# A change to a kernel

A Trainium2 kernel in Tile. Each change is traced through the code before it is run; then its result is given, and at the end why.

## The inputs

From the reference program:

~~~python
D_MODEL = 1024
BATCH = 1
SEQ = 1024
DEPTH = 2
RET_HEADS = 4
RET_HEAD_DIM = 128
RET_CHUNK = 128
DSA_HEADS = 8
DSA_HEAD_DIM = 64
DSA_PATTERNS = ((128, 1), (512, 4), (2048, 16))
DSA_BLOCK = 128
T5_BUCKETS = 32
T5_MAX_DIST = 2048
MLSTM_HEADS = 4
MLSTM_HEAD_DIM = 256
MLSTM_CHUNK = 128
MLSTM_CONV = 4
D_FF = 2816
FFN_CONV = 3
LN_EPS = 1e-5
DEEPNORM_ALPHA = (2.0 * DEPTH) ** 0.25
DEEPNORM_BETA = (8.0 * DEPTH) ** -0.25
N_EVEN = (DEPTH + 1) // 2
N_ODD = DEPTH // 2
RET_W = RET_HEADS * RET_HEAD_DIM
DSA_W = DSA_HEADS * DSA_HEAD_DIM
MIX_W_EVEN = RET_W + DSA_W
EVEN_IN = 4 * RET_W + 3 * DSA_W
EVEN_SPLITS = (RET_W, 2 * RET_W, 3 * RET_W, 4 * RET_W, 4 * RET_W + DSA_W, 4 * RET_W + 2 * DSA_W)
MLSTM_W = MLSTM_HEADS * MLSTM_HEAD_DIM
ODD_IN = 4 * MLSTM_W + 2 * MLSTM_HEADS
ODD_SPLITS = (2 * MLSTM_W, 3 * MLSTM_W, 4 * MLSTM_W)
kernel_name = "hybrid_retention_dilated_mlstm_deepnorm"
_drawn_inputs = setup_inputs
def setup_inputs(seed: int = 0) -> dict:
    key = jax.random.key(seed)
    ks = jax.random.split(key, 16)
    f32 = jnp.float32
    def nrm(k, shape, scale):
        return jax.random.normal(k, shape, f32) * scale
    d_in = D_MODEL ** -0.5
    x = nrm(ks[0], (BATCH, SEQ, D_MODEL), 1.0)
    even_scale = np.ones(EVEN_IN, np.float32)
    even_scale[2 * RET_W:3 * RET_W] = DEEPNORM_BETA
    even_scale[4 * RET_W + 2 * DSA_W:] = DEEPNORM_BETA
    even_w_in = nrm(ks[1], (N_EVEN, D_MODEL, EVEN_IN), d_in) * jnp.asarray(even_scale)
    even_w_out = nrm(ks[2], (N_EVEN, MIX_W_EVEN, D_MODEL), MIX_W_EVEN ** -0.5 * DEEPNORM_BETA)
    rel_bias = nrm(ks[3], (T5_BUCKETS, DSA_HEADS), 0.5)
    odd_scale = np.ones(ODD_IN, np.float32)
    odd_scale[2 * MLSTM_W:3 * MLSTM_W] = DEEPNORM_BETA
    odd_w_in = nrm(ks[4], (N_ODD, D_MODEL, ODD_IN), d_in) * jnp.asarray(odd_scale)
    i_bias = nrm(ks[5], (N_ODD, MLSTM_HEADS), 0.1)
    f_bias = jnp.linspace(3.0, 6.0, MLSTM_HEADS, dtype=f32) + nrm(ks[6], (N_ODD, MLSTM_HEADS), 0.1)
    odd_gate_b = jnp.concatenate([i_bias, f_bias], axis=-1)
    odd_conv_w = nrm(ks[7], (N_ODD, MLSTM_CONV, 2 * MLSTM_W), MLSTM_CONV ** -0.5)
    odd_w_out = nrm(ks[8], (N_ODD, MLSTM_W, D_MODEL), MLSTM_W ** -0.5 * DEEPNORM_BETA)
    ffn_w_up = nrm(ks[9], (DEPTH, D_MODEL, 2 * D_FF), d_in * DEEPNORM_BETA)
    ffn_conv_w = nrm(ks[10], (DEPTH, FFN_CONV, D_FF), FFN_CONV ** -0.5)
    ffn_conv_b = nrm(ks[11], (DEPTH, D_FF), 0.02)
    ffn_w_down = nrm(ks[12], (DEPTH, D_FF, D_MODEL), D_FF ** -0.5 * DEEPNORM_BETA)
    ln_g = 1.0 + nrm(ks[13], (DEPTH, 2, D_MODEL), 0.02)
    ln_b = nrm(ks[14], (DEPTH, 2, D_MODEL), 0.02)
    return {"x": x, "even_w_in": even_w_in, "even_w_out": even_w_out, "rel_bias": rel_bias, "odd_w_in": odd_w_in, "odd_gate_b": odd_gate_b, "odd_conv_w": odd_conv_w, "odd_w_out": odd_w_out, "ffn_w_up": ffn_w_up, "ffn_conv_w": ffn_conv_w, "ffn_conv_b": ffn_conv_b, "ffn_w_down": ffn_w_down, "ln_g": ln_g, "ln_b": ln_b}
def setup_inputs(seed=0):
    import zlib
    import numpy as np
    out = dict(_drawn_inputs(seed))
    spreads = {}
    factors = {'rel_bias': 7.818, 'odd_conv_w': 42.984, 'ffn_conv_b': 8.0, 'odd_w_out': 2.743}
    for name, (base, spread) in spreads.items():
        noise = np.random.default_rng([zlib.crc32(name.encode()), seed]).standard_normal(out[name].shape)
        drawn = base * np.exp(spread * noise) if base else spread * noise
        out[name] = __import__('jax').numpy.asarray(drawn.astype(out[name].dtype))
    for name, factor in factors.items():
        out[name] = (out[name] * factor).astype(out[name].dtype)
    return out
~~~

## The kernel

This version passes the check below. Parts that the changes do not touch are left out, as marked.

~~~python
import math
from contextlib import ExitStack, contextmanager
import numpy as np
import concourse.bass as bass
import concourse.tile as tile
from concourse import mybir
from concourse.masks import make_identity
F32 = mybir.dt.float32
F32R = mybir.dt.float32r
AF = mybir.ActivationFunctionType
ALU = mybir.AluOpType
PSUM = bass.MemoryType.PSUM
DRAM = bass.MemoryType.DRAM
P = 128
S = 1024
D = 1024
NT = S // P
KT = D // P
HALF = 512
DEPTH = 2
RET_HEADS = 4
DSA_HEADS = 8
ML_HEADS = 4
ML_DIM = 256
# ... lines 25 to 29 left out
VLEN = S + P - 1
GROUP = 3
LAG = 2
def shape_tables():
# ... lines 34 to 38 left out
    ctab = np.concatenate([cos, cos], 0)
    stab = np.concatenate([-sin, sin], 0)
# ... lines 41 to 46 left out
    qw = np.exp(lg[:, None] * (idx + 1)[None, :]).astype(f32)
    qw = np.broadcast_to(qw.reshape(1, -1), (P, RET_HEADS * P))
# ... lines 49 to 54 left out
    ret = np.concatenate([ctab, stab, dec, qw, kw], 1).astype(f32)
# ... lines 56 to 64 left out
    onehot[bucket, np.arange(VLEN)] = (times > 0).astype(f32)
    nlog = np.where(times > 0, -np.log(np.maximum(times, 1)), BIG).astype(f32)
    nlog = np.broadcast_to(nlog, (DSA_HEADS, VLEN))
    return {
# ... lines 69 to 74 stand in the diff
        pool = lambda name, **kw: ctx.enter_context(tc.tile_pool(name=name, **kw))
        self.const = pool("const", bufs=1)
        self.opp = pool("opp", bufs=1)
# ... lines 78 to 84 stand in the diff
        make_identity(nc, self.ident)
        self.half = self.const.tile([P, 1], F32, name="half")
        nc.gpsimd.memset(self.half, -0.5)
# ... lines 88 to 98 stand in the diff
    def split(self, raw, shape, tag, pool=None):
        nc, pool = self.nc, pool or self.wp
        hi = pool.tile(shape, F32R, name=f"{tag}h", tag=f"{tag}h")
        lo = pool.tile(shape, F32R, name=f"{tag}l", tag=f"{tag}l")
        nc.scalar.copy(out=hi, in_=raw)
        nc.vector.tensor_sub(out=lo, in0=raw, in1=hi)
        return hi, lo
    def split_slab(self, raw):
        return [self.split(raw[:, 4 * b:4 * b + 4, :], [P, 4, P], "w") for b in range(2)]
    def cols(self, w, c0):
        raw = self.rawp.tile([P, KT, P], F32, name="raw", tag="raw")
        self.nc.sync.dma_start(out=raw, in_=w[:, c0:c0 + P].rearrange("(k p) c -> p k c", p=P))
        return self.split_slab(raw)
    def project(self, slab, name="pj"):
        nc = self.nc
        ps = self.pj.tile([P, S], F32, name=name, tag="pj")
        for h in range(2):
            c = slice(h * HALF, (h + 1) * HALF)
# ... lines 117 to 122 stand in the diff
        for k in range(4):
            nc.tensor.matmul(ps, lhsT=ah[:, k, :], rhs=bh[:, k, :], start=start and k == 0, stop=False)
            nc.tensor.matmul(ps, lhsT=ah[:, k, :], rhs=bl[:, k, :], start=False, stop=False)
            nc.tensor.matmul(ps, lhsT=al[:, k, :], rhs=bh[:, k, :], start=False, stop=stop and k == 3)
    def to_operand(self, xt, t):
        nc = self.nc
        c = slice(t * P, (t + 1) * P)
        for g in range(2):
            ps = self.pst("xT")
            for j in range(4):
                k = 4 * g + j
                nc.tensor.transpose(out=ps[:, j * P:(j + 1) * P], in_=xt[:, k * P:(k + 1) * P], identity=self.ident)
            v = ps.rearrange("p (j c) -> p j c", c=P)
            nc.scalar.copy(out=self.op_hi[:, 4 * g:4 * g + 4, c], in_=v)
# ... lines 137 to 143 stand in the diff
        nc.tensor.transpose(out=ps[:, 0:n], in_=rows[0:n, :], identity=self.ident[0:n, 0:n])
        out = self.const.tile([P, n], F32, name=name)
        nc.vector.tensor_copy(out=out, in_=ps[:, 0:n])
        return out
    def rstd(self, var, n):
        nc = self.nc
        ve = self.small.tile([P, n], F32, name="ve", tag=f"ve{n}")
        nc.vector.tensor_scalar_add(out=ve, in0=var, scalar1=EPS)
        r = self.small.tile([P, n], F32, name="rs", tag=f"rs{n}")
        nc.gpsimd.tensor_tensor(out=r, in0=ve, in1=self.half.to_broadcast([P, n]), op=ALU.pow)
        return r
    def norm_tile(self, x, gb):
        nc = self.nc
        st = self.small.tile([P, 12], F32, name="st", tag="st")
        for h in range(2):
            nc.vector.bn_stats(out=st[:, 6 * h:6 * h + 6], in_=x[:, h * HALF:(h + 1) * HALF])
        mv = self.small.tile([P, 2], F32, name="mv", tag="mv")
# ... lines 161 to 164 left out
    def load_gb(self, pool, tag, g, b):
        out = []
        for ap in (g, b):
            t = pool.tile([P, D], F32, name="gb", tag=tag)
# ... lines 169 to 181 stand in the diff
            for dh in range(2):
                dc = slice(dh * HALF, (dh + 1) * HALF)
                w = []
                for kk in range(KT // 2):
                    raw = self.rawp.tile([P, 2, HALF], F32, name="raw", tag="raw")
                    nc.sync.dma_start(out=raw, in_=w_out[2 * kk * P:(2 * kk + 2) * P, dc].rearrange("(k p) c -> p k c", p=P))
                    w.append(self.split(raw, [P, 2, HALF], "d", dp))
                for t in range(NT):
                    tt = slice(t * P, (t + 1) * P)
                    if dh == 0:
# ... lines 192 to 203 stand in the diff
                        nc.sync.dma_start(out=x_after[tt, :], in_=xs[t])
                        if t >= LAG:
                            self.to_operand(xs[t - LAG], t - LAG)
            for t in range(NT - LAG, NT):
                self.to_operand(xs[t], t)
    def combine(self, cp, tp):
        nc = self.nc
        q = lambda kh, th: tuple(o[:, 4 * kh:4 * kh + 4, th * HALF:(th + 1) * HALF] for o in (self.op_hi, self.op_lo))
        b11, b21, b12, b22 = q(0, 0), q(1, 0), q(0, 1), q(1, 1)
# ... lines 213 to 221 stand in the diff
            v1, v, e = tmp("v1"), tmp("v"), tmp("e")
            eng.tensor_sub(out=v1, in0=at(b12, 0), in1=at(b11, 0))
            eng.tensor_sub(out=e, in0=at(b12, 1), in1=at(b11, 1))
            eng.tensor_add(out=v1, in0=v1, in1=e)
            put(t1, v1)
            eng.tensor_sub(out=v, in0=at(b22, 0), in1=v1)
            eng.tensor_add(out=v, in0=v, in1=at(b22, 1))
            put(t2, v)
            v3, e = tmp("v3"), tmp("e")
            eng.tensor_sub(out=v3, in0=at(b22, 0), in1=at(b12, 0))
            eng.tensor_sub(out=e, in0=at(b22, 1), in1=at(b12, 1))
            eng.tensor_add(out=v3, in0=v3, in1=e)
            put(t3, v3)
            eng.tensor_sub(out=v, in0=at(b21, 0), in1=v)
            eng.tensor_add(out=v, in0=v, in1=at(b21, 1))
            put(b12, v)
        return b11, b21, b22, t1, t2, t3, b12
    def pair_raw(self, w, c0):
        raws = []
        for b in range(2):
            raw = self.rawp.tile([P, 4, 2 * P], F32, name="raw", tag="raw")
            self.nc.sync.dma_start(out=raw, in_=w[4 * b * P:4 * (b + 1) * P, c0:c0 + 2 * P].rearrange("(k p) c -> p k c", p=P))
            raws.append(raw)
        return [[raws[b][:, :, a * P:(a + 1) * P] for b in range(2)] for a in range(2)]
# ... lines 246 to 258 stand in the diff
        b11, b21, b22, t1, t2, t3, nt4 = B
        A = self.pair_raw(w, c0)
        part = lambda v: self.split(v, [P, 4, P], "w")
        tmp = lambda n: tp.tile([P, 4, P], F32, name=n, tag="s")
        first, second = slice(0, HALF), slice(HALF, S)
        s1, s2, s3 = tmp("s1"), tmp("s2"), tmp("s3")
        nc.gpsimd.tensor_add(out=s1, in0=A[1][0], in1=A[1][1])
        nc.gpsimd.tensor_sub(out=s2, in0=s1, in1=A[0][0])
        nc.gpsimd.tensor_sub(out=s3, in0=A[0][0], in1=A[1][0])
        c1, u2, u3, u4 = (tp.tile([P, HALF], F32, name=n, tag="c") for n in ("c1", "u2", "u3", "u4"))
        def times(x, y):
            ps = self.pst("up")
            self.product(ps, part(x), y, True, True)
            return ps
        nc.scalar.copy(out=c1, in_=times(A[0][0], b11))
# ... lines 274 to 276 left out
        ps = times(s1, t1)
# ... lines 278 to 283 left out
    def ffn(self, layer, x_dram, w_up, conv_w, conv_b, w_down, gb_of, out):
        nc, tc = self.nc, self.tc
        par = self.row_table(
# ... lines 287 to 290 left out
        tile4 = lambda n: self.xp.tile([P, S], F32, name=n, tag="xs")
        with tc.tile_pool(name="comb", bufs=1) as cp, tc.tile_pool(name="tmp", bufs=3) as tp:
            B = None
            def pair(c0, out):
# ... lines 295 to 317 left out
        with tc.tile_pool(name="act", bufs=6) as ap, tc.tile_pool(name="gb", bufs=2) as gp:
# ... lines 319 to 321 left out
            xs = []
            for t in range(NT):
                xs.append(tile4("xs"))
                nc.sync.dma_start(out=xs[t], in_=x_dram[t * P:(t + 1) * P, :])
            for n in sizes:
# ... lines 327 to 330 left out
                    raw = self.rawp.tile([P, S], F32, name="raw", tag="raw")
                    nc.sync.dma_start(out=raw, in_=act[f])
                    acts.append(self.split(raw, [P, S], "a", ap))
                    raw = self.rawp.tile([P, D], F32, name="raw", tag="raw")
# ... lines 335 to 337 left out
                for t in range(NT):
                    tt = slice(t * P, (t + 1) * P)
                    for dh in range(2):
# ... lines 341 to 347 left out
                        if fs[0] == 0:
                            nc.vector.scalar_tensor_tensor(out=xs[t][:, dc], in0=xs[t][:, dc], scalar=ALPHA, in1=ps, op0=ALU.mult, op1=ALU.add)
                        else:
                            nc.vector.tensor_add(out=xs[t][:, dc], in0=xs[t][:, dc], in1=ps)
                    if last:
                        self.norm_tile(xs[t], gb)
                        nc.sync.dma_start(out=out[tt, :], in_=xs[t])
                        if layer + 1 < DEPTH and t >= LAG:
                            self.to_operand(xs[t - LAG], t - LAG)
                if last and layer + 1 < DEPTH:
                    for t in range(NT - LAG, NT):
                        self.to_operand(xs[t], t)
    def even_mixer(self, w_in, rel_bias, t_onehot, t_nlog, t_ret):
# ... lines 361 to 368 stand in the diff
                nc.scalar.dma_start(out=rb, in_=rel_bias)
                nc.scalar.dma_start(out=oh, in_=t_onehot)
                nc.scalar.dma_start(out=nl, in_=t_nlog)
                for c0 in range(0, VLEN, HALF):
                    n = min(HALF, VLEN - c0)
                    ps = self.pst("bias")
# ... lines 375 to 413 stand in the diff
            row = bass.AP(vd.tensor, vd.offset + (2 * pair + hh) * VLEN, [[1, P], [1, S]])
            nc.sync.dma_start(out=bt, in_=row)
            bias.append(bt)
        heads = (slice(0, 64), slice(64, P))
        probs, pts = {}, {}
        def logits(i):
            n = P * (i + 1)
            ps = [self.pj.tile([P, S], F32, name="s", tag="pj") for _ in heads]
            for c0 in range(0, n, HALF):
                m = min(HALF, n - c0)
                for hh, hp in enumerate(heads):
                    nc.tensor.matmul(ps[hh][:, c0:c0 + m], lhsT=qT[hp, i * P:(i + 1) * P], rhs=kT[hp, c0:c0 + m], start=True, stop=True)
            for hh in range(2):
                p = dp.tile([P, S], F32, name="p", tag="p", bufs=3)
                mn = self.small.tile([P, 1], F32, name="mn", tag="mn")
                nc.vector.tensor_tensor_reduce(
                    out=p[:, 0:n], in0=ps[hh][:, 0:n], in1=bias[hh][:, S - n:], op0=ALU.add, op1=ALU.min,
                    scale=1.0, scalar=3.0e38, accum_out=mn)
                den = self.small.tile([P, 1], F32, name="den", tag="den")
                nc.scalar.activation(out=p[:, 0:n], in_=p[:, 0:n], func=AF.Exp, scale=-1.0, bias=mn, accum_out=den)
                rd = self.small.tile([P, 1], F32, name="rd", tag="rd")
                nc.vector.reciprocal(out=rd, in_=den)
                nc.gpsimd.tensor_scalar_mul(out=p[:, 0:n], in0=p[:, 0:n], scalar1=rd)
                probs[i, hh] = p
# ... lines 438 to 451 stand in the diff
            ps = pts["o"][:, (i % 4) * P:(i % 4 + 1) * P]
            for j in range(i + 1):
                for hh, hp in enumerate(heads):
                    nc.tensor.matmul(ps[hp, :], lhsT=v[:, j, hp], rhs=pts[i, hh][:, j, :], start=j == 0, stop=j == i)
            if i % 4 == 3:
                nc.scalar.copy(out=c3(y[:, (i - 3) * P:(i + 1) * P]), in_=c3(pts["o"])[:, :, ::-1])
# ... lines 458 to 502 stand in the diff
                n = 4 * b + j
                nc.tensor.transpose(out=ps[:, j * P:(j + 1) * P], in_=kT[:, n * P:(n + 1) * P], identity=self.ident)
            nc.scalar.activation(out=kt, in_=c3(ps), func=AF.Copy, scale=kw)
            ps = self.pst("sr")
            for j in range(4):
                c = slice((4 * b + j) * P, (4 * b + j + 1) * P)
                nc.tensor.matmul(ps[:, j * P:(j + 1) * P], lhsT=kT[:, c], rhs=qT[:, c], start=True, stop=True)
            sT = rp.tile([P, 4, P], F32, name="sT", tag="sT", bufs=2)
            nc.vector.tensor_mul(out=sT, in0=c3(ps), in1=dec.unsqueeze(1).to_broadcast([P, 4, P]))
            kv = self.pst("kv")
# ... lines 513 to 518 stand in the diff
                c = slice(n * P, (n + 1) * P)
# ... lines 520 to 526 stand in the diff
                        nc.vector.tensor_copy(out=r, in_=kv[:, jc])
# ... lines 528 to 533 stand in the diff
                nc.vector.bn_stats(out=st[:, j, :], in_=yp[:, j * P:(j + 1) * P])
                nc.vector.bn_aggr(out=mv[:, j, :], in_=st[:, j, :])
            rs = self.rstd(mv[:, :, 1], 4)
            yn = rp.tile([P, 4, P], F32, name="yn", tag="yn", bufs=2)
            for j in range(4):
                nc.vector.tensor_scalar(out=yn[:, j, :], in0=yp[:, j * P:(j + 1) * P], scalar1=mv[:, j, 0:1], scalar2=rs[:, j:j + 1], op0=ALU.subtract, op1=ALU.mult)
# ... lines 540 to 548 stand in the diff
        tab = gp.tile([P, (1 + H) * P], F32, name="otab")
        nc.sync.dma_start(out=tab, in_=t_odd)
        raw = self.rawp.tile([P, KT, P], F32, name="raw", tag="raw")
        nc.gpsimd.memset(raw, 0.0)
        for r0, c0 in ((0, g0), (32, g0 + H)):
            nc.sync.dma_start(out=raw[:, :, r0:r0 + H], in_=w_in[:, c0:c0 + H].rearrange("(k p) c -> p k c", p=P))
        gbias = gp.tile([P, 1], F32, name="gbias")
        nc.sync.dma_start(out=gbias[0:H, :], in_=gate_b[0:H].unsqueeze(1))
# ... lines 557 to 563 stand in the diff
        nc.vector.tensor_scalar(out=f[mid], in0=ps[mid], scalar1=gbias[mid], scalar2=0.0, op0=ALU.add, op1=ALU.min)
# ... lines 565 to 571 stand in the diff
        nc.vector.tensor_tensor_scan(out=a[lo], data0=m[lo], data1=f[lo], initial=0.0, op0=ALU.mult, op1=ALU.add)
        G = row("G")
        nc.gpsimd.memset(G, 0.0)
        nc.vector.tensor_sub(out=G[lo], in0=li[lo], in1=a[lo])
        nc.vector.memset(m[lo], 0.0)
        nc.vector.tensor_copy(out=c3(m[lo])[:, 1:NT, 0:1], in_=c3(a[lo])[:, 0:NT - 1, P - 1:P])
        mx = gp.tile([P, S], F32, name="mx")
        nc.vector.tensor_tensor_scan(out=mx[lo], data0=m[lo], data1=G[lo], initial=0.0, op0=ALU.add, op1=ALU.max)
        mp = gp.tile([H, NT], F32, name="mp")
        nc.vector.memset(mp, 0.0)
        nc.vector.tensor_add(out=mp[:, 1:NT], in0=c3(mx[lo])[:, 0:NT - 1, P - 1], in1=c3(a[lo])[:, 0:NT - 1, P - 1])
        t = row("t")
# ... lines 584 to 593 left out
        gt = gp.tile([P, NT, 4, H], F32, name="gt")
        for t0 in range(0, NT, 4):
# ... lines 596 to 599 left out
        aold = gp.tile([P, H, NT], F32, name="aold")
        ps = self.pst("aold")
        for h in range(H):
            nc.tensor.matmul(ps[:, h * NT:(h + 1) * NT], lhsT=tab[0:H, (1 + h) * P:(2 + h) * P], rhs=last, start=True, stop=True)
        nc.vector.tensor_copy(out=aold, in_=ps[:, 0:H * NT].rearrange("p (h n) -> p h n", h=H))
        nc.vector.tensor_scalar_mul(out=mx[lo], in0=mx[lo], scalar1=-1.0)
        return tab, mx, gt, aold
    def conv_silu(self, ps, out, par, f, n, taps):
        nc = self.nc
        col = lambda k: par[:, k * n + f:k * n + f + 1]
# ... lines 610 to 612 left out
        nc.scalar.activation(out=out, in_=out, func=AF.Silu)
    def odd_mixer(self, w_in, gate_b, conv_w, t_odd):
        nc, tc = self.nc, self.tc
# ... lines 616 to 631 stand in the diff
                ps = self.project(self.cols(w_in, f * P), "qk")
# ... lines 633 to 653 stand in the diff
            ps = self.pst("mxb")
            nc.tensor.matmul(ps, lhsT=tab[0:H, (1 + h) * P:(2 + h) * P], rhs=mx[0:H, bc], start=True, stop=True)
            E = gp.tile([P, 4, P], F32, name="E", tag="E", bufs=1)
            nc.vector.tensor_tensor(out=E, in0=c3(ps), in1=tab[:, 0:P].unsqueeze(1).to_broadcast([P, 4, P]), op=ALU.add)
            for j in range(4):
                nc.scalar.activation(out=E[:, j, :], in_=E[:, j, :], func=AF.Exp, bias=gt[:, 4 * b + j, 0, h:h + 1])
            ps = self.pst("sm_")
            for j in range(4):
                c = slice((4 * b + j) * P, (4 * b + j + 1) * P)
                for d in range(2):
# ... lines 664 to 669 stand in the diff
                num = gp.tile([P, ML_DIM + 1], F32, name="num", tag="num", bufs=2)
                if n > 0:
                    pi = self.pst("inter")
                    for d in range(2):
                        nc.tensor.matmul(pi[:, 0:ML_DIM + 1], lhsT=qT[d][:, c], rhs=state[:, d, :], start=d == 0, stop=d == 1)
                    nc.scalar.activation(out=num, in_=pi[:, 0:ML_DIM + 1], func=AF.Copy, scale=gt[:, n, 1, h:h + 1])
                pn = self.pst("intra")
                nc.tensor.matmul(pn[:, 0:ML_DIM + 1], lhsT=E[:, j, :], rhs=v[:, n, :], start=True, stop=True)
                if n > 0:
                    nc.vector.tensor_add(out=num, in0=num, in1=pn[:, 0:ML_DIM + 1])
                else:
                    nc.vector.tensor_copy(out=num, in_=pn[:, 0:ML_DIM + 1])
# ... lines 682 to 688 left out
                if n < NT - 1:
                    ps = self.pst("ktm")
                    for d in range(2):
                        nc.tensor.transpose(out=ps[:, d * P:(d + 1) * P], in_=kT[d][:, c], identity=self.ident)
                    kt = gp.tile([P, ML_DIM], F32, name="ktm", tag="ktm", bufs=2)
                    nc.scalar.activation(out=kt, in_=ps[:, 0:ML_DIM], func=AF.Copy, scale=gt[:, n, 2, h:h + 1])
                    new = gp.tile([P, 2, ML_DIM + 1], F32, name="state", tag="state", bufs=2)
                    for d in range(2):
                        kv = self.pst("kvm")
                        nc.tensor.matmul(kv[:, 0:ML_DIM + 1], lhsT=kt[:, d * P:(d + 1) * P], rhs=v[:, n, :], start=True, stop=True)
                        if n == 0:
                            nc.vector.tensor_copy(out=new[:, d, :], in_=kv[:, 0:ML_DIM + 1])
# ... lines 701 to 712 stand in the diff
        m = Trunk(tc, ctx, cd)
        x0 = a["x"][0]
        out = a["out"][0]
        x1, x2 = (m.dram.tile([S, D], F32, name=n) for n in ("x1", "x2"))
# ... lines 717 to 735 stand in the diff
def kernel(**inputs):
    import concourse.bacc as bacc
    from concourse.bass_utils import run_bass_kernel_spmd
# ... lines 739 to 741 left out
    for name, arr in [(n, inputs[n]) for n in _INS] + list(tables.items()):
# ... lines 743 to 750 left out
~~~

## The check

Each version is built for the chip and then run in the instruction-level simulator with its race detector on. The run must end, and the outputs must be finite and agree with the reference within bounds. A version can fail by a data race, a semaphore race, a deadlock, NaN or inf, wrong values, a read of memory that it has not written, or a refusal by the build. The simulator fills memory that was never written with NaN and refuses most reads of bytes that still belong to an earlier tile. Tile gives a tile its slot at its first write; tiles of one tag take their slots in the order in which the code first writes them, while other ready work may be reordered; a deadlock over slots is found when the kernel is built.

## Change 1, to the kernel above

~~~diff
--- before.py
+++ after.py
@@ -69,6 +69,15 @@
         "t_ret": np.ascontiguousarray(ret), "t_odd": np.ascontiguousarray(odd),
         "t_onehot": onehot, "t_nlog": np.ascontiguousarray(nlog),
     }, cd
+def c3(a):
+    return a.rearrange("p (n c) -> p n c", c=P)
+def drain(steps):
+    for _ in steps:
+        pass
+def interleave(steps, other):
+    for _ in steps:
+        next(other, None)
+    drain(other)
 class Trunk:
     def __init__(self, tc, ctx, cd):
         self.tc, self.nc, self.ctx, self.cd = tc, tc.nc, ctx, cd
@@ -78,7 +87,7 @@
         self.rawp = pool("rawp", bufs=4)
         self.wp = pool("wp", bufs=7)
         self.xp = pool("xp", bufs=8)
-        self.small = pool("small", bufs=6)
+        self.small = pool("small", bufs=4)
         self.dram = pool("dram", bufs=1, space=DRAM)
         nc = self.nc
         self.ident = self.const.tile([P, P], F32, name="ident")
@@ -88,11 +97,10 @@
         self.op_hi = self.opp.tile([P, KT, S], F32R, name="op_hi")
         self.op_lo = self.opp.tile([P, KT, S], F32R, name="op_lo")
     @contextmanager
-    def psum(self, wide, narrow):
+    def psum(self, **pools):
         with ExitStack() as ctx:
-            if wide:
-                self.pj = ctx.enter_context(self.tc.tile_pool(name="pj", bufs=wide, space=PSUM))
-            self.sm = ctx.enter_context(self.tc.tile_pool(name="sm", bufs=narrow, space=PSUM))
+            for name, bufs in pools.items():
+                setattr(self, name, ctx.enter_context(self.tc.tile_pool(name=name, bufs=bufs, space=PSUM)))
             yield
     def pst(self, name="sm"):
         return self.sm.tile([P, HALF], F32, name=name, tag="sm")
@@ -117,6 +125,12 @@
             for b in range(2):
                 self.product(ps[:, c], slab[b], (self.op_hi[:, 4 * b:4 * b + 4, c], self.op_lo[:, 4 * b:4 * b + 4, c]), b == 0, b == 1)
         return ps
+    def project_half(self, slab, h, name="pr"):
+        ps = self.pr.tile([P, HALF], F32, name=name, tag="pr")
+        c = slice(h * HALF, (h + 1) * HALF)
+        for b in range(2):
+            self.product(ps, slab[b], (self.op_hi[:, 4 * b:4 * b + 4, c], self.op_lo[:, 4 * b:4 * b + 4, c]), b == 0, b == 1)
+        return ps
     def product(self, ps, a, b, start, stop):
         nc = self.nc
         (ah, al), (bh, bl) = a, b
@@ -137,7 +151,7 @@
             nc.vector.tensor_sub(out=self.op_lo[:, 4 * g:4 * g + 4, c], in0=v, in1=self.op_hi[:, 4 * g:4 * g + 4, c])
     def row_table(self, src, n, name):
         nc = self.nc
-        rows = self.const.tile([P, P], F32, name=f"{name}_rows")
+        rows = self.const.tile([P, P], F32, name="rows", tag="rows")
         for r0, ap in src:
             nc.sync.dma_start(out=rows[r0:r0 + ap.shape[0], :], in_=ap)
         ps = self.pst("rows")
@@ -169,13 +183,13 @@
             self.nc.sync.dma_start(out=t, in_=ap.partition_broadcast(P))
             out.append(t)
         return out
-    def mixer_out(self, y, w_out, x_dram, gb_of, x_after):
+    def mixer_out(self, y, w_out, x_dram, gb_of, x_after, order):
         nc, tc = self.nc, self.tc
         with tc.tile_pool(name="outw", bufs=4) as dp, tc.tile_pool(name="outg", bufs=2) as gp:
             gb = self.load_gb(gp, "gb", *gb_of)
             for h in range(2):
                 c = slice(h * HALF, (h + 1) * HALF)
-                for k in range(KT):
+                for k in order:
                     nc.scalar.copy(out=self.op_hi[:, k, c], in_=y[k][:, c])
                     nc.vector.tensor_sub(out=self.op_lo[:, k, c], in0=y[k][:, c], in1=self.op_hi[:, k, c])
             xs = [None] * NT
@@ -192,12 +206,12 @@
                         xs[t] = self.xp.tile([P, D], F32, name="xs", tag="xs")
                         nc.sync.dma_start(out=xs[t], in_=x_dram[tt, :])
                     ps = self.pst("mix")
-                    for k in range(KT):
+                    for i, k in enumerate(order):
                         hi, lo = w[k // 2]
                         hi, lo = hi[:, k % 2, :], lo[:, k % 2, :]
-                        nc.tensor.matmul(ps, lhsT=self.op_hi[:, k, tt], rhs=hi, start=k == 0, stop=False)
+                        nc.tensor.matmul(ps, lhsT=self.op_hi[:, k, tt], rhs=hi, start=i == 0, stop=False)
                         nc.tensor.matmul(ps, lhsT=self.op_hi[:, k, tt], rhs=lo, start=False, stop=False)
-                        nc.tensor.matmul(ps, lhsT=self.op_lo[:, k, tt], rhs=hi, start=False, stop=k == KT - 1)
+                        nc.tensor.matmul(ps, lhsT=self.op_lo[:, k, tt], rhs=hi, start=False, stop=i == KT - 1)
                     nc.vector.scalar_tensor_tensor(out=xs[t][:, dc], in0=xs[t][:, dc], scalar=ALPHA, in1=ps, op0=ALU.mult, op1=ALU.add)
                     if dh == 1:
                         self.norm_tile(xs[t], gb)
@@ -213,9 +227,9 @@
         new = lambda n: tuple(cp.tile([P, 4, HALF], F32R, name=f"{n}{i}") for i in "hl")
         t1, t2, t3 = new("t1"), new("t2"), new("t3")
         for k in range(4):
-            eng = nc.vector if k % 2 else nc.gpsimd
+            eng, tag = (nc.gpsimd, "c") if k == 0 else (nc.vector, "s")
             at = lambda o, i: o[i][:, k, :]
-            tmp = lambda n: tp.tile([P, HALF], F32, name=n, tag="s")
+            tmp = lambda n: tp.tile([P, HALF], F32, name=n, tag=tag)
             def put(dst, v):
                 nc.scalar.copy(out=at(dst, 0), in_=v)
                 eng.tensor_sub(out=at(dst, 1), in0=v, in1=at(dst, 0))
@@ -246,13 +260,13 @@
     def pair_direct(self, w, c0, out):
         nc = self.nc
         A = self.pair_raw(w, c0)
-        for a in range(2):
-            slab = [self.split(A[a][b], [P, 4, P], "w") for b in range(2)]
-            for th in range(2):
-                c = slice(th * HALF, (th + 1) * HALF)
+        slabs = [[self.split(A[a][b], [P, 4, P], "w") for b in range(2)] for a in range(2)]
+        for th in range(2):
+            c = slice(th * HALF, (th + 1) * HALF)
+            for a in range(2):
                 ps = self.pst("up")
                 for b in range(2):
-                    self.product(ps, slab[b], (self.op_hi[:, 4 * b:4 * b + 4, c], self.op_lo[:, 4 * b:4 * b + 4, c]), b == 0, b == 1)
+                    self.product(ps, slabs[a][b], (self.op_hi[:, 4 * b:4 * b + 4, c], self.op_lo[:, 4 * b:4 * b + 4, c]), b == 0, b == 1)
                 nc.scalar.copy(out=out[a][:, c], in_=ps)
     def pair_seven(self, w, c0, out, B, tp):
         nc = self.nc
@@ -361,8 +375,8 @@
         nc, tc = self.nc, self.tc
         y = [None] * KT
         vd = self.dram.tile([DSA_HEADS, VLEN], F32, name="vd")
-        with tc.tile_pool(name="u", bufs=7) as up:
-            with tc.tile_pool(name="bias0", bufs=1) as bp:
+        with tc.tile_pool(name="u", bufs=7) as up, tc.tile_pool(name="uh", bufs=2) as uh:
+            with tc.tile_pool(name="bias0", bufs=1) as bp, self.psum(sm=2):
                 rb = bp.tile([32, DSA_HEADS], F32, name="rb")
                 oh = bp.tile([32, VLEN], F32, name="oh")
                 nl = bp.tile([DSA_HEADS, VLEN], F32, name="nl")
@@ -375,39 +389,53 @@
                     nc.tensor.matmul(ps[0:DSA_HEADS, 0:n], lhsT=rb, rhs=oh[:, c0:c0 + n], start=True, stop=True)
                     nc.vector.scalar_tensor_tensor(out=nl[:, c0:c0 + n], in0=ps[0:DSA_HEADS, 0:n], scalar=-1.0, in1=nl[:, c0:c0 + n], op0=ALU.mult, op1=ALU.add)
                 nc.scalar.dma_start(out=vd, in_=nl)
-            with tc.tile_pool(name="dsa", bufs=1) as dp:
-                for pair in range(DSA_HEADS // 2):
-                    y[4 + pair] = self.dsa_pair(pair, w_in, up, dp, vd)
-            with tc.tile_pool(name="ret", bufs=1) as rp:
+            pairs, rets = DSA_HEADS // 2, RET_HEADS
+            have = {}
+            with tc.tile_pool(name="dsa", bufs=1) as dp, self.psum(pj=2, pr=1, sm=3):
+                drain(self.dsa_inputs(0, w_in, up, uh, have))
+                for pair in range(pairs):
+                    nxt = self.dsa_inputs(pair + 1, w_in, up, uh, have) if pair + 1 < pairs else iter(())
+                    y[4 + pair] = self.xp.tile([P, S], F32, name="yd", tag="xs")
+                    interleave(self.dsa_core(pair, have[pair], y[4 + pair], dp, vd), nxt)
+            with tc.tile_pool(name="ret", bufs=1) as rp, self.psum(pr=3, sm=5):
                 tab = rp.tile([P, 2 * S + 2 * RET_HEADS * P + RET_HEADS], F32, name="rtab")
                 nc.sync.dma_start(out=tab, in_=t_ret)
-                for h in range(RET_HEADS):
-                    y[h] = self.ret_head(h, w_in, up, rp, tab)
+                drain(self.ret_inputs(0, w_in, up, uh, tab, have))
+                for h in range(rets):
+                    nxt = self.ret_inputs(h + 1, w_in, up, uh, tab, have) if h + 1 < rets else iter(())
+                    y[h] = have["r", h]["g"]
+                    interleave(self.ret_core(h, have["r", h], y[h], rp, tab), nxt)
         return y
-    def to_tokens(self, src, dst_of):
-        nc = self.nc
-        for t0 in range(0, NT, 4):
-            ps = self.pst("tok")
-            for j in range(4):
-                nc.tensor.transpose(out=ps[:, j * P:(j + 1) * P], in_=src[:, (t0 + j) * P:(t0 + j + 1) * P], identity=self.ident)
-            nc.vector.tensor_copy(out=dst_of(t0), in_=ps.rearrange("p (j c) -> p j c", c=P))
-    def dsa_pair(self, pair, w_in, up, dp, vd):
+    def to_tokens(self, src, dst):
+        nc = self.nc
+        ps = self.pst("tok")
+        for j in range(4):
+            nc.tensor.transpose(out=ps[:, j * P:(j + 1) * P], in_=src[:, j * P:(j + 1) * P], identity=self.ident)
+        nc.vector.tensor_copy(out=dst, in_=ps.rearrange("p (j c) -> p j c", c=P))
+    def dsa_inputs(self, pair, w_in, up, uh, have):
         nc = self.nc
         base = 4 * RET_HEADS * P
         w = DSA_HEADS * 64
-        ps = self.project(self.cols(w_in, base + pair * P), "qd")
-        qT = up.tile([P, S], F32, name="qT", tag="u")
-        c3 = lambda a: a.rearrange("p (n c) -> p n c", c=P)
-        nc.scalar.mul(out=c3(qT), in_=c3(ps)[:, :, ::-1], mul=-0.125)
-        ps = self.project(self.cols(w_in, base + w + pair * P), "kd")
-        kT = up.tile([P, S], F32, name="kT", tag="u")
-        nc.vector.tensor_copy(out=kT, in_=ps)
-        ps = self.project(self.cols(w_in, base + 2 * w + pair * P), "vd")
-        vT = up.tile([P, S], F32, name="vT", tag="u")
-        nc.scalar.copy(out=vT, in_=ps)
-        v = up.tile([P, NT, P], F32, name="v", tag="u")
-        self.to_tokens(vT, lambda t0: v[:, t0:t0 + 4, :])
-        y = self.xp.tile([P, S], F32, name="yd", tag="xs")
+        tile4 = lambda n: up.tile([P, S], F32, name=n, tag="u")
+        have[pair] = {}
+        for i, n in enumerate("qkv"):
+            slab = self.cols(w_in, base + i * w + pair * P)
+            dst = have[pair][n] = tile4(n)
+            for h in range(2):
+                c = slice(h * HALF, (h + 1) * HALF)
+                ps = self.project_half(slab, h)
+                if n == "q":
+                    nc.scalar.mul(out=c3(dst[:, c]), in_=c3(ps)[:, :, ::-1], mul=-0.125)
+                elif n == "k":
+                    nc.vector.tensor_copy(out=dst[:, c], in_=ps)
+                else:
+                    vT = uh.tile([P, HALF], F32, name="vT", tag="uh")
+                    nc.scalar.copy(out=vT, in_=ps)
+                    self.to_tokens(vT, c3(dst[:, c]))
+                yield
+    def dsa_core(self, pair, src, y, dp, vd):
+        nc = self.nc
+        qT, kT, v = src["q"], src["k"], c3(src["v"])
         bias = []
         for hh in range(2):
             bt = dp.tile([P, S], F32, name="bias", tag="bias", bufs=2)
@@ -438,14 +466,14 @@
         def transposed(i):
             for hh in range(2):
                 p = probs[i, hh]
-                pt = pts[i, hh] = dp.tile([P, NT, P], F32, name="pt", tag="pt", bufs=3)
+                pt = pts[i, hh] = dp.tile([P, NT, P], F32, name="pt", tag="pt", bufs=2)
                 for j0 in range(0, i + 1, 4):
                     nj = min(4, i + 1 - j0)
                     ps = self.pst("pT")
                     for j in range(j0, j0 + nj):
                         nc.tensor.transpose(out=ps[:, (j - j0) * P:(j - j0 + 1) * P], in_=p[:, j * P:(j + 1) * P], identity=self.ident)
                     eng = nc.scalar.copy if (hh + j0 // 4) % 2 else nc.vector.tensor_copy
-                    eng(out=pt[:, j0:j0 + nj, :], in_=ps[:, 0:nj * P].rearrange("p (j c) -> p j c", c=P))
+                    eng(out=pt[:, j0:j0 + nj, :], in_=c3(ps[:, 0:nj * P]))
         def values(i):
             if i % 4 == 0:
                 pts["o"] = self.pst("o")
@@ -458,45 +486,48 @@
         for i in range(NT + 2):
             if i < NT:
                 logits(i)
+            if i >= 2:
+                values(i - 2)
             if 1 <= i <= NT:
                 transposed(i - 1)
-            if i >= 2:
-                values(i - 2)
-        return y
-    def ret_head(self, h, w_in, up, rp, tab):
+            yield
+    def ret_inputs(self, h, w_in, up, uh, tab, have):
         nc = self.nc
         w = RET_HEADS * P
-        ctab, stab = tab[:, 0:S], tab[:, S:2 * S]
+        tile4 = lambda n: up.tile([P, S], F32, name=n, tag="u")
+        got = have["r", h] = {}
+        for n, c0 in (("k", w), ("v", 2 * w), ("q", 0), ("g", 3 * w)):
+            slab = self.cols(w_in, c0 + h * P)
+            dst = got[n] = self.xp.tile([P, S], F32, name="yr", tag="xs") if n == "g" else tile4(n)
+            for half in range(2):
+                c = slice(half * HALF, (half + 1) * HALF)
+                ps = self.project_half(slab, half)
+                if n in "kq":
+                    sw = uh.tile([P, HALF], F32, name="sw", tag="uh")
+                    nc.vector.tensor_mul(out=dst[:, c], in0=ps, in1=tab[:, c])
+                    nc.scalar.copy(out=sw[0:64, :], in_=ps[64:P, :])
+                    nc.scalar.copy(out=sw[64:P, :], in_=ps[0:64, :])
+                    nc.vector.tensor_mul(out=sw, in0=sw, in1=tab[:, S + half * HALF:S + (half + 1) * HALF])
+                    nc.vector.tensor_add(out=dst[:, c], in0=dst[:, c], in1=sw)
+                elif n == "v":
+                    vT = uh.tile([P, HALF], F32, name="vT", tag="uh")
+                    nc.scalar.copy(out=vT, in_=ps)
+                    self.to_tokens(vT, c3(dst[:, c]))
+                else:
+                    nc.scalar.activation(out=dst[:, c], in_=ps, func=AF.Silu)
+                yield
+    def ret_core(self, h, src, y, rp, tab):
+        nc = self.nc
+        w = RET_HEADS * P
         dec = tab[:, 2 * S + h * P:2 * S + (h + 1) * P]
         qw = tab[:, 2 * S + w + h * P:2 * S + w + (h + 1) * P]
         kw = tab[:, 2 * S + 2 * w + h:2 * S + 2 * w + h + 1]
-        def rotated(c0, name):
-            ps = self.project(self.cols(w_in, c0 + h * P), name)
-            out = up.tile([P, S], F32, name=f"{name}T", tag="u")
-            sw = up.tile([P, S], F32, name="sw", tag="u")
-            nc.vector.tensor_mul(out=out, in0=ps, in1=ctab)
-            nc.scalar.copy(out=sw[0:64, :], in_=ps[64:P, :])
-            nc.scalar.copy(out=sw[64:P, :], in_=ps[0:64, :])
-            nc.vector.tensor_mul(out=sw, in0=sw, in1=stab)
-            nc.vector.tensor_add(out=out, in0=out, in1=sw)
-            return out
-        kT = rotated(w, "k")
-        ps = self.project(self.cols(w_in, 2 * w + h * P), "vr")
-        vT = up.tile([P, S], F32, name="vT", tag="u")
-        nc.scalar.copy(out=vT, in_=ps)
-        v = up.tile([P, NT, P], F32, name="v", tag="u")
-        self.to_tokens(vT, lambda t0: v[:, t0:t0 + 4, :])
-        qT = rotated(0, "q")
-        qTw = up.tile([P, S], F32, name="qTw", tag="u")
-        c3 = lambda a: a.rearrange("p (n c) -> p n c", c=P)
-        nc.vector.tensor_mul(out=c3(qTw), in0=c3(qT), in1=qw.unsqueeze(1).to_broadcast([P, NT, P]))
-        ps = self.project(self.cols(w_in, 3 * w + h * P), "g")
-        gate = up.tile([P, S], F32, name="gate", tag="u")
-        nc.scalar.activation(out=gate, in_=ps, func=AF.Silu)
-        y = self.xp.tile([P, S], F32, name="yr", tag="xs")
+        qT, kT, v = src["q"], src["k"], c3(src["v"])
         r_prev = None
         for b in range(2):
             bc = slice(b * HALF, (b + 1) * HALF)
+            qTw = rp.tile([P, HALF], F32, name="qTw", tag="qTw", bufs=2)
+            nc.gpsimd.tensor_mul(out=c3(qTw), in0=c3(qT[:, bc]), in1=qw.unsqueeze(1).to_broadcast([P, 4, P]))
             kt = rp.tile([P, 4, P], F32, name="kt", tag="kt", bufs=2)
             ps = self.pst("kt")
             for j in range(4):
@@ -513,6 +544,7 @@
             for j in range(4):
                 if 4 * b + j < NT - 1:
                     nc.tensor.matmul(kv[:, j * P:(j + 1) * P], lhsT=kt[:, j, :], rhs=v[:, 4 * b + j, :], start=True, stop=True)
+            yield
             yp = self.pst("yr")
             for j in range(4):
                 n = 4 * b + j
@@ -520,7 +552,7 @@
                 jc = slice(j * P, (j + 1) * P)
                 nc.tensor.matmul(yp[:, jc], lhsT=sT[:, j, :], rhs=v[:, n, :], start=True, stop=n == 0)
                 if n > 0:
-                    nc.tensor.matmul(yp[:, jc], lhsT=qTw[:, c], rhs=r_prev, start=False, stop=True)
+                    nc.tensor.matmul(yp[:, jc], lhsT=qTw[:, jc], rhs=r_prev, start=False, stop=True)
                 if n < NT - 1:
                     r = rp.tile([P, P], F32, name="r", tag="r", bufs=3)
                     if n == 0:
@@ -528,6 +560,7 @@
                     else:
                         nc.vector.scalar_tensor_tensor(out=r, in0=r_prev, scalar=self.cd[h], in1=kv[:, jc], op0=ALU.mult, op1=ALU.add)
                     r_prev = r
+                yield
             st = self.small.tile([P, 4, 6], F32, name="str", tag="str")
             mv = self.small.tile([P, 4, 2], F32, name="mvr", tag="mvr")
             for j in range(4):
@@ -540,9 +573,9 @@
             ps = self.pst("yT")
             for j in range(4):
                 nc.tensor.transpose(out=ps[:, j * P:(j + 1) * P], in_=yn[:, j, :], identity=self.ident)
-            nc.vector.tensor_mul(out=y[:, bc], in0=ps, in1=gate[:, bc])
-        return y
-    def odd_gates(self, w_in, gate_b, t_odd, up, gp):
+            nc.vector.tensor_mul(out=y[:, bc], in0=ps, in1=y[:, bc])
+            yield
+    def odd_gates(self, w_in, gate_b, t_odd, gp):
         nc = self.nc
         H = ML_HEADS
         g0 = 4 * ML_HEADS * ML_DIM
@@ -557,7 +590,7 @@
         nc.sync.dma_start(out=gbias[32:32 + H, :], in_=gate_b[H:2 * H].unsqueeze(1))
         ps = self.project(self.split_slab(raw), "gates")
         lo, mid = slice(0, H), slice(32, 32 + H)
-        row = lambda n: up.tile([P, S], F32, name=n, tag="u")
+        row = lambda n: self.xp.tile([P, S], F32, name=n, tag="xs")
         li, f, e = row("li"), row("f"), row("e")
         nc.vector.tensor_scalar_add(out=li[lo], in0=ps[lo], scalar1=gbias[lo])
         nc.scalar.activation(out=e[mid], in_=ps[mid], func=AF.Abs, bias=gbias[mid])
@@ -565,7 +598,6 @@
         nc.scalar.activation(out=e[mid], in_=e[mid], func=AF.Exp, scale=-1.0)
         nc.scalar.activation(out=e[mid], in_=e[mid], func=AF.Ln, bias=1.0)
         nc.vector.tensor_sub(out=f[lo], in0=f[mid], in1=e[mid])
-        c3 = lambda a: a.rearrange("p (n c) -> p n c", c=P)
         m, a = row("m"), row("a")
         nc.vector.memset(m[lo], 1.0)
         nc.vector.memset(c3(m[lo])[:, :, 0:1], 0.0)
@@ -616,16 +648,18 @@
         y = []
         par = self.row_table([(0, conv_w.rearrange("k (f p) -> (k f) p", p=P))], 64, "oddconv")
         with tc.tile_pool(name="ou", bufs=8) as up, tc.tile_pool(name="og", bufs=1) as gp:
-            gates = self.odd_gates(w_in, gate_b, t_odd, up, gp)
+            gates = self.odd_gates(w_in, gate_b, t_odd, gp)
+            have = {}
+            inputs = lambda h: self.ml_inputs(h, w_in, par, up, gp, have) if h < ML_HEADS else iter(())
+            drain(inputs(0))
             for h in range(ML_HEADS):
-                y += self.ml_head(h, w_in, par, gates, up, gp)
+                y += have[h][3]
+                interleave(self.ml_core(h, have[h], gates, gp), inputs(h + 1))
         return y
-    def ml_head(self, h, w_in, par, gates, up, gp):
-        nc = self.nc
-        tab, mx, gt, aold = gates
-        H, W = ML_HEADS, ML_HEADS * ML_DIM
-        c3 = lambda a: a.rearrange("p (n c) -> p n c", c=P)
-        qk = []
+    def ml_inputs(self, h, w_in, par, up, gp, have):
+        nc = self.nc
+        W = ML_HEADS * ML_DIM
+        qk, og = [], []
         for part in range(2):
             for d in range(2):
                 f = part * 8 + 2 * h + d
@@ -633,21 +667,28 @@
                 t = up.tile([P, S], F32, name="qk", tag="u")
                 self.conv_silu(ps, t, par, f, 16, 4)
                 qk.append(t)
-        qT, kT = qk[0:2], qk[2:4]
+                yield
+        for d in range(2):
+            ps = self.project(self.cols(w_in, 3 * W + (2 * h + d) * P), "om")
+            o = self.xp.tile([P, S], F32, name="ym", tag="xs")
+            nc.scalar.activation(out=o, in_=ps, func=AF.Sigmoid)
+            og.append(o)
+            yield
         v = gp.tile([P, NT, ML_DIM + 1], F32, name="v", tag="v")
+        have[h] = qk[0:2], qk[2:4], v, og
         nc.gpsimd.memset(v[:, :, ML_DIM:], 1.0)
         for d in range(2):
             ps = self.project(self.cols(w_in, 2 * W + (2 * h + d) * P), "vm")
-            vT = up.tile([P, S], F32, name="vT", tag="u")
-            nc.scalar.copy(out=vT, in_=ps)
-            self.to_tokens(vT, lambda t0: v[:, t0:t0 + 4, d * P:(d + 1) * P])
-        og, y = [], []
-        for d in range(2):
-            ps = self.project(self.cols(w_in, 3 * W + (2 * h + d) * P), "om")
-            o = up.tile([P, S], F32, name="og", tag="u")
-            nc.scalar.activation(out=o, in_=ps, func=AF.Sigmoid)
-            og.append(o)
-            y.append(self.xp.tile([P, S], F32, name="ym", tag="xs"))
+            for b in range(2):
+                vT = gp.tile([P, HALF], F32, name="vT", tag="vT", bufs=1)
+                nc.scalar.copy(out=vT, in_=ps[:, b * HALF:(b + 1) * HALF])
+                self.to_tokens(vT, v[:, 4 * b:4 * b + 4, d * P:(d + 1) * P])
+            yield
+    def ml_core(self, h, src, gates, gp):
+        nc = self.nc
+        tab, mx, gt, aold = gates
+        qT, kT, v, y = src
+        H = ML_HEADS
         state = None
         for b in range(2):
             bc = slice(b * HALF, (b + 1) * HALF)
@@ -664,6 +705,7 @@
                     nc.tensor.matmul(ps[:, j * P:(j + 1) * P], lhsT=kT[d][:, c], rhs=qT[d][:, c], start=d == 0, stop=d == 1)
             nc.vector.scalar_tensor_tensor(out=E, in0=c3(ps), scalar=1.0 / 16.0, in1=E, op0=ALU.mult, op1=ALU.mult)
             yb = gp.tile([P, 4, ML_DIM], F32, name="yb", tag="yb")
+            yield
             for j in range(4):
                 n = 4 * b + j
                 c = slice(n * P, (n + 1) * P)
@@ -701,12 +743,12 @@
                         else:
                             nc.vector.scalar_tensor_tensor(out=new[:, d, :], in0=state[:, d, :], scalar=aold[:, h, n:n + 1], in1=kv[:, 0:ML_DIM + 1], op0=ALU.mult, op1=ALU.add)
                     state = new
+                yield
             for d in range(2):
                 ps = self.pst("yTm")
                 for j in range(4):
                     nc.tensor.transpose(out=ps[:, j * P:(j + 1) * P], in_=yb[:, j, d * P:(d + 1) * P], identity=self.ident)
-                nc.vector.tensor_mul(out=y[d][:, bc], in0=ps, in1=og[d][:, bc])
-        return y
+                nc.vector.tensor_mul(out=y[d][:, bc], in0=ps, in1=y[d][:, bc])
 def build(tc, a, cd):
     nc = tc.nc
     with ExitStack() as ctx:
@@ -717,19 +759,19 @@
         m.act = m.dram.tile([NF, P, S], F32, name="act")
         ln = lambda l, i: (a["ln_g"][l, i], a["ln_b"][l, i])
         ffn = lambda l, dst: m.ffn(l, x1, a["ffn_w_up"][l], a["ffn_conv_w"][l], a["ffn_conv_b"][l], a["ffn_w_down"][l], ln(l, 1), dst)
-        with m.psum(2, 4):
+        with m.psum(sm=6):
             for t in range(NT):
                 xt = m.xp.tile([P, D], F32, name="x0", tag="xs")
                 nc.sync.dma_start(out=xt, in_=x0[t * P:(t + 1) * P, :])
                 m.to_operand(xt, t)
-            y = m.even_mixer(a["even_w_in"][0], a["rel_bias"], a["t_onehot"], a["t_nlog"], a["t_ret"])
-            m.mixer_out(y, a["even_w_out"][0], x0, ln(0, 0), x1)
-        with m.psum(0, 8):
+        y = m.even_mixer(a["even_w_in"][0], a["rel_bias"], a["t_onehot"], a["t_nlog"], a["t_ret"])
+        with m.psum(sm=8):
+            m.mixer_out(y, a["even_w_out"][0], x0, ln(0, 0), x1, (4, 5, 6, 7, 0, 1, 2, 3))
             ffn(0, x2)
-        with m.psum(2, 4):
+        with m.psum(pj=2, sm=4):
             y = m.odd_mixer(a["odd_w_in"][0], a["odd_gate_b"][0], a["odd_conv_w"][0], a["t_odd"])
-            m.mixer_out(y, a["odd_w_out"][0], x2, ln(1, 0), x1)
-        with m.psum(0, 8):
+        with m.psum(sm=8):
+            m.mixer_out(y, a["odd_w_out"][0], x2, ln(1, 0), x1, range(KT))
             ffn(1, out)
 _INS = ["x", "even_w_in", "even_w_out", "rel_bias", "odd_w_in", "odd_gate_b", "odd_conv_w", "odd_w_out",
         "ffn_w_up", "ffn_conv_w", "ffn_conv_b", "ffn_w_down", "ln_g", "ln_b"]
~~~

### Trace

1. Hunks in order.
- `c3`, `drain` and `interleave` become module functions.
- `small` goes from 6 to 4 bufs.
- `psum(**pools)` opens named PSUM pools; `project_half` uses tag `pr`, one bank.
- `row_table` shares tag `rows`.
- `mixer_out` takes `order`.
- `combine` uses tag `c` for its gpsimd temporaries.
- `pair_direct` reorders its loops.
- `even_mixer` gains `uh`, per-phase PSUM pools and generators.
- `to_tokens` handles one half.
- `pt` goes from 3 to 2 bufs, with `values` before `transposed`.
- Retention: half-width `qTw`, and the gate lives in `y`.
- `odd_gates` rows move to `xs`.
- `ml_head` splits into `ml_inputs` and `ml_core`, interleaved.
- `build` opens PSUM per phase.

2. PSUM banks. Each 2 KiB bank holds 512 fp32 and there are 8, as the Trainium skill's PSUM page states.
- Dsa: `pj=2` at two banks each is 4, plus `pr=1` and `sm=3`: 8.
- Ret: 3+5 = 8.
- Odd: 4+4 = 8.
- The bias phase has `sm=2`, closed before dsa opens.
- `self.pj` is used only in dsa `logits` and the odd layer, both with the pool open. This closes.

3. Does `order` mismatch the weights? `w[k // 2]` and `hi[:, k % 2, :]` are still indexed by k; start is on i == 0 and stop on i == 7. All eight k are visited. Closed by `enumerate(order)`.

4. `combine` temporaries. Only k = 0 uses tag `c`, with 3 slots. v1, v and e are live; then v3 takes the old e's slot, free after `add v1, v1, e`, and the new e takes v1's slot after `sub v = b22 - v1`. v stays live for `in1=v`. That is three live tiles, so no slot is missing. `pair_seven`'s `c` tiles have the same size, [P, 512] fp32.

5. Dsa slots. Tag `u`: 3 tiles for the current pair and 3 for the next is 6 of 7. For `p` (3 slots), p(i,1) needs p(i-1,0) gone. Its transposes need a `pt` slot, freed by `values(i-2)`, which reads pts written one trip earlier and needs only `o`. For `sm` (3), `o` may span four trips, leaving two for `pT` and `tok`. Each of those is evacuated into a tile whose slot does not wait on later `sm` work: `pt` waits for `values(i-2)`, which stands before it in code and writes the already held or earlier `o`. No cycle.

6. Is v complete before its readers? `drain(self.dsa_inputs(0...))` covers pair 0; for later pairs there are six input steps against ten core yields, so all are traced before the next core. `ret_inputs` has 8 steps. `ret_core` yields per b: 1 + 4 + 1 = 6, total 12. Also complete, and `drain(other)` catches any remainder.

7. Retention in place: `y[:, bc]` holds Silu(gate), and `tensor_mul(out=y[:, bc], in0=ps, in1=y[:, bc])` has one PSUM input, same addresses. `qTw[:, jc]` has jc relative to the half, matching the per-b tile. gpsimd `tensor_mul` touches `qT` and `tab`, both SBUF. Tag `xs` holds 4 `yd` + 4 `yr` = 8 of 8; `mixer_out` reads them before taking new ones. In `sm` (5), kv and yp are held over yields, with room left for tok.

8. Space, odd layer, in bytes.
- opp 65536 + rawp 16384 + wp 28672 + xp 32768 = 143360.
- `ou` 32768 gives 176128.
- `og`: tab 2560, mx 4096, gbias and mp 64, gt 512, aold 128, num 2112, E 2048, v 8224, yb 4096, ktm 2048, state 4160, vT 2048 = 32096, giving 208224.
- The const tiles are about 2.0 KB, and the visible `small` tiles with 4 bufs are about 1.8 KB, giving about 212.0 KB against about 212,800.

Lines 682 to 688 and 584 to 593 may hold more tiles, so the total is not closed. Against the passing code, vT adds 2048, while the shared `rows` and the smaller `small` return about 1.9 KB. The risk of a refusal is small.

9. Odd layer, `xs`: rows li, f, e, m, a, G, t take the same count of slots as the old 8-slot `u`, and `gates` returns none of them. `ym` then needs 2 per head, 8 in all. Tag `u`: 4 per head, two heads, 8 of 8. These close.

10. Tag `v` in `og`: the pool is `tc.tile_pool(name="og", bufs=1)` and the call is `gp.tile([P, NT, ML_DIM + 1], F32, name="v", tag="v")` with no bufs. So there is one slot. Can the next head's v be written while `ml_core` still needs the old one? `ml_inputs` steps: 1 to 4 are qk, 5 and 6 are om, 7 is the memset of v plus vm d=0, 8 is vm d=1. `ml_core(0)` yields: 1 after E of b=0, 2 to 5 after n=0..3, 6 after E of b=1, 7 after n=4, 8 after n=5, 9 after n=6, 10 after n=7. So the new v's first write stands in code between n=4 and n=5, and its slot is released only after n=5, 6 and 7 have run `matmul(pn..., rhs=v[:, n, :])`.

11. That alone is a delay if those matmuls may move ahead. So which resources do the waiting pieces hold? Step 7 writes two `tok` tiles from `self.pst("tok")`, tag `sm`, in the pool of 4. Each is freed only by `nc.vector.tensor_copy(out=dst...)` with dst in the new v, which has no slot. vT with bufs=1 does not stop the transposes: each vT is freed once they have read it. `project` for vm uses `pj`, freed by the scalar copies.

12. Continue in tag order. After step 7, two of the four `sm` slots are held. n=5 then takes inter, intra, ktm, kvm, kvm in turn through the other two, each freed by a copy into num, kt or new; this proceeds. Step 8 then writes two more `tok` tiles, which take the remaining two slots. All four are now held by tiles waiting for v.

13. Next in `sm` order is n=6: `pi = self.pst("inter")`. It needs a slot, so it waits for a `tok` copy, which waits for the new v, which waits for the old v's release, which waits for n=6's and n=7's `pn` matmuls, whose tiles come after `pi` in the same tag. The cycle is closed. Tiles of one tag are first written in code order, so no reordering lifts n=6 above the toks. It occurs at head 0 already.

14. Weighing. The even layer and both `mixer_out` calls trace clean. The odd layer closes a slot cycle on every schedule: one `v` slot, four `sm` slots, four `tok` tiles. This is found when the kernel is built, so no numerical fault can come first. Only a space refusal from unseen tiles could precede it, and that is less likely. The forecast is a deadlock.

Verdict before the run: it deadlocks (chance of passing: 4 in 100).

### Result

The version deadlocked.

~~~text
DeadlockException: Deadlock detected!
Tile v_11553 (needed by I-11554, InstMemset from kernel.py::679) is waiting for a slot of tag 'v' (without tag= or offset=, a tile's tag is its name) of pool 'og' (bufs=1); all of that tag's slots are held by v_10843.
Tile inter_11732 (needed by I-11733, InstMatmult from kernel.py::716) is waiting for a slot of tag 'sm' of pool 'sm' (bufs=4); all of that tag's slots are held by tok_11616, tok_11624, tok_11717, tok_11725.
Tile qk_11861 (needed by I-11862, InstActivation from kernel.py::642) is waiting for a slot of tag 'u' of pool 'ou' (bufs=8); all of that tag's slots are held by qk_10520, qk_10585, qk_10650, qk_10715, qk_11073, qk_11160, qk_11251, qk_11342.
Tile qk_11990 (needed by I-11991, InstMatmult from kernel.py::138) is waiting for a slot of tag 'pj' of pool 'pj' (bufs=2); all of that tag's slots are held by qk_11812, qk_11899.
Tile raw_12677 (needed by I-12678, InstDMACopy from kernel.py::118) is waiting for a slot of tag 'raw' (without tag= or offset=, a tile's tag is its name) of pool 'rawp' (bufs=4); all of that tag's slots are held by raw_12254, raw_12343, raw_12444, raw_12590.
Tile wh_12260 (needed by I-12262, InstTensorCopy from kernel.py::111) is waiting for a slot of tag 'wh' (without tag= or offset=, a tile's tag is its name) of pool 'wp' (bufs=7); all of that tag's slots are held by wh_11982, wh_11986, wh_12073, wh_12077, wh_12164, wh_12168, wh_12256.
If the tiles on a line above must be live at the same time, raise bufs= for their tag or give some of them another tag.
  line 789, in kernel: with tile.TileContext(nc) as tc:
~~~

## Trying a fix

Steps 10 to 13 found it: `v_11553` waits for `v_10843`, and `inter_11732` for the four `tok` tiles. A repair must trace the new `v` after n=7; bufs=2 would cost 8224 bytes where step 8 shows almost none free. Three empty steps do this.

~~~diff
--- before.py
+++ after.py
@@ -675,4 +675,6 @@
             og.append(o)
             yield
+        for _ in range(3):
+            yield
         v = gp.tile([P, NT, ML_DIM + 1], F32, name="v", tag="v")
         have[h] = qk[0:2], qk[2:4], v, og
~~~

The `v` step becomes step 10, resumed after the tenth core yield, so every `pn` read of the old `v` precedes it in code and its `tok` tiles wait only for earlier work. Step 11 is drained before the next core. Neither slots nor bytes are added. The last `mixer_out` and `ffn` follow code already scheduled once. A space refusal or a numerical fault hidden by the deadlock remains possible, but passing is likely. Chance of passing: 88 in 100.

The patched version passed the check.

The run confirms that the three empty steps remove the cycle and that the patched version builds, ends and agrees with the reference in the simulator; it was not run on a chip. The patch cures the fault for the check. In code order, the `vm` steps no longer stand between the current head's last n steps. The try's "must" is too strict: with two empty steps the new `v` would stand after n=6, and n=7's `inter` and `intra` could still pass through the two `sm` slots that its first two `tok` tiles leave. That variant was not run. That bufs=2 would not fit rests on step 8's total, which leans on left-out lines, and was not run either. It does not prove any hunk of change 1 alone.

## Why change 1 failed

The rule: tiles of one tag are first written in code order, as the text of the check says, and a slot frees only after the last use of its tile. A tile that stands in the code before the last use of the tile whose slot it takes may only wait, but not when the work waiting for it holds all the slots of a tag that this last use still needs. If it does hold them, the build deadlocks. In the kernel before change 1, `ml_head` ran to its end before the next head's `v` and `tok` tiles stood in the code.

On a chip. The build stops while the instructions are being ordered, so no program exists and nothing reaches a chip.

The trace in hindsight. Steps 10 to 13 decided it and hold. Step 8's total leaned on left-out lines and on estimates for the const and `small` tiles, and step 9's row count on left-out lines. The patched version keeps every line of change 1 and adds only the empty steps. Its pass settles in the simulator, for the version as a whole, the doubts over space, the even layer, the `xs` slots and the shared `c` tag.

To carry over. When a change moves later work ahead of the last steps of earlier work, check where each tile of a tag with no spare slot is first written relative to the last use of the tile whose slot it takes, and count the slots of other tags that are held by work waiting on it. Here four `tok` tiles waiting on one `v` slot filled the tag the core still needed.
